# A change to a kernel

A Trainium2 kernel in raw Bass. Each change is traced through the code before it is run; then its result is given, and at the end why.

## The inputs

From the reference program:

~~~python
D_MODEL = 1024
BATCH = 1
SEQ = 256
DEPTH = 1
CHUNK = 64
EPS = 1e-6
ATTN_HEAD_DIM = 64
ATTN_WIDTH = D_MODEL // 2
ATTN_HEADS = ATTN_WIDTH // ATTN_HEAD_DIM
LEFT_CHUNKS = 8
BAND = (LEFT_CHUNKS + 1) * CHUNK
REL_CLIP = 128
N_REL = 2 * REL_CLIP + 1
DN_HEAD_DIM = 128
DN_WIDTH = D_MODEL - ATTN_WIDTH
DN_HEADS = DN_WIDTH // DN_HEAD_DIM
CONV_WIDTH = 4
MIX_WIDTH = ATTN_WIDTH + DN_WIDTH
IN_PROJ_WIDTH = 3 * ATTN_WIDTH + 4 * DN_WIDTH + 2 * DN_HEADS
PEER_HEADS = 8
PEER_KEY_DIM = 256
PEER_HALF = PEER_KEY_DIM // 2
N_KEYS = 128
N_EXPERTS = N_KEYS * N_KEYS
PEER_TOPK = 16
PEER_BLOCK = 128
HG_HEADS = 8
HG_DK = 128
HG_DV = 128
HG_KEY_WIDTH = HG_HEADS * HG_DK
HG_WIDTH = HG_HEADS * HG_DV
SB_HEADS = 16
SB_DH = 64
SB_WIDTH = SB_HEADS * SB_DH
SB_BLOCK = 128
FF_HIDDEN = (8 * D_MODEL + 3 * 256 - 1) // (3 * 256) * 256
IN_SPLITS = (HG_KEY_WIDTH, HG_KEY_WIDTH, HG_WIDTH, HG_WIDTH, SB_WIDTH, SB_WIDTH, SB_WIDTH, D_MODEL, D_MODEL)
IN_WIDTH = sum(IN_SPLITS)
def setup_inputs(seed=0):
    out = dict(first_inputs(seed))
    for name, value in second_inputs(seed + 1).items():
        if name != "x":
            out[name + "_2"] = value
    return out
def setup_inputs(seed=0):
    import zlib
    import numpy as np
    out = dict(_drawn_inputs(seed))
    spreads = {}
    factors = {'norm1_gain': 5.356,
     'attn_q_gain': 8.0,
     'attn_k_gain': 8.0,
     'attn_out_gain': 23.629,
     'dn_a_log': 3.118,
     'dn_out_gain': 7.685,
     'norm2_gain': 10.959,
     'peer_query_gain': 13.057,
     'norm1_gain_2': 3.928,
     'hg_out_norm_2': 107.8,
     'sb_q_norm_2': 40.235,
     'sb_k_norm_2': 36.854,
     'norm2_gain_2': 14.806}
    for name, (base, spread) in spreads.items():
        noise = np.random.default_rng([zlib.crc32(name.encode()), seed]).standard_normal(out[name].shape)
        drawn = base * np.exp(spread * noise) if base else spread * noise
        out[name] = jnp.asarray(drawn.astype(out[name].dtype))
    for name, factor in factors.items():
        out[name] = (out[name] * factor).astype(out[name].dtype)
    return out
~~~

## The kernel

This version passes the check below. Parts that the changes do not touch are left out, as marked.

~~~python
from contextlib import ExitStack
import concourse.bass as bass
from concourse import mybir
F32 = mybir.dt.float32
F32R = mybir.dt.float32r
U32 = mybir.dt.uint32
BF16 = mybir.dt.bfloat16
ALU = mybir.AluOpType
ACT = mybir.ActivationFunctionType
AX = mybir.AxisListType.X
P = 128
D = 1024
KT = D // P
S = 256
# ... lines 15 to 17 left out
SLOTS = 4
SLOT = 2048
# ... lines 20 to 22 left out
O_CONST = 0
# ... lines 24 to 28 left out
O_RING = O_W_LO + BUFFERS * UNIT
O_R = O_RING + SLOTS * SLOT
O_PICKS = O_R + P * S
O_ONE = O_PICKS + 3 * S + 640
O_ST = O_ONE + 2048
WORDS = O_ST + 1024
class Stream:
# ... lines 36 to 48 left out
    def words(self, n, first, count):
# ... lines 50 to 87 left out
class Pieces:
# ... lines 89 to 92 left out
    def __getitem__(self, key):
        _, k, tokens = key
        return self.piece(k)[:, k if k < 2 else (k + 2) % 4, tokens]
def build(nc, A, out):
    with ExitStack() as ctx:
        lead = ctx.enter_context(nc.sbuf_tensor("lead", [P, O_R], F32))
        mem = ctx.enter_context(nc.sbuf_tensor("mem", [P, WORDS - O_R], F32))
# ... lines 100 to 117 left out
        def at(off, *shape):
            n = 1
            for s in shape:
                n *= s
            v = lead[:, off:off + n] if off < O_R else mem[:, off - O_R:off - O_R + n]
            if len(shape) == 2:
                v = v.rearrange("p (a b) -> p a b", b=shape[1])
            elif len(shape) == 3:
                v = v.rearrange("p (a b c) -> p a b c", b=shape[1], c=shape[2])
            return v
        def wide(ap, n):
            return ap.unsqueeze(2).to_broadcast([ap.shape[0], ap.shape[1], n])
# ... lines 130 to 136 left out
        iota = at(O_CONST + 896, P)
# ... lines 138 to 145 left out
        def atr(off, *shape):
            n = shape[0] * (shape[1] if len(shape) > 1 else 1)
# ... lines 148 to 154 left out
            return v.rearrange("p (a b) -> p a b", b=shape[1]) if len(shape) == 2 else v
# ... lines 156 to 177 left out
        FF = A["w_ffn_out_2"].shape[1]
# ... lines 179 to 201 left out
        def split_hi(act, n, g, u, rounds):
# ... lines 203 to 205 left out
            act.copy(w_hi[g % BUFFERS], st.words(n, u * UNIT, UNIT)).then_inc(hi_ready, 1)
        def split_lo(dve, n, g, u, rounds):
            dve.wait_ge(hi_ready, rounds * (UPC * SLOTS) + (g + 1))
            dve.tensor_tensor(w_lo[g % BUFFERS], st.words(n, u * UNIT, UNIT), w_hi[g % BUFFERS].bitcast(F32),
                              ALU.subtract).then_inc(lo_ready, 1)
        def await_unit(pe, g, rounds):
            pe.wait_ge(lo_ready, rounds * (UPC * SLOTS) + (g + 1))
        def three(pe, o, lhs, rhs, start, stop, **kw):
            for i, (a, b) in enumerate(((0, 0), (0, 1), (1, 0))):
# ... lines 215 to 270 left out
        def transposes(pe, pairs):
            for o, i in pairs:
                last = pe.transpose(o, i, ident[0:i.shape[0], 0:i.shape[0]])
# ... lines 274 to 283 left out
        def turned_lo(dve, s_hi, s_lo, b0=0, o_hi=O_X_HI, o_lo=O_X_LO):
            for q in range(4):
                dve.wait_ge(s_hi, b0 + q + 1)
                hi, lo = (atr(o, KT * S)[:, q * 512:(q + 1) * 512] for o in (o_hi, o_lo))
                dve.tensor_tensor(lo, ps[:, b0 + q, :], hi.bitcast(F32), ALU.subtract).then_inc(s_lo, 1)
        x = at(O_R, TT, D)
        O_MODS = O_R + TT * D
# ... lines 291 to 293 left out
        c_wide = at(O_R + P * S + 776 + 3 * D, KT, P // 2)
# ... lines 295 to 309 left out
        O_FILL = O_R + P * S + 776
# ... lines 311 to 316 left out
        late_tiles = [at(O_R + (4 + i) * D, D) for i in range(KT)]
# ... lines 318 to 320 left out
        gate_turned = at(O_R + 4 * D, P)[0:KT]
# ... lines 322 to 354 left out
        def load_gate(eng, row):
            eng.wait_ge(s_grow, 16)
            eng.dma_start(row, gate_rows.to_broadcast([P, D])).then_inc(s_grow, 16)
# ... lines 358 to 366 left out
        class Norm:
# ... lines 368 to 389 left out
            def lo(self, dve, q):
                dve.wait_ge(self.s_hi, 2 * q + 2)
                ks = (2 * q, 2 * q + 1)
                if self.shift is None:
                    for k in ks:
                        dve.scalar_tensor_tensor(out=x_lo[:, k, :], in0=self.bank(k), scalar=self.scale[:, k:k + 1],
                                                 in1=x_hi[:, k, :].bitcast(F32), op0=ALU.mult,
                                                 op1=ALU.subtract).then_inc(self.s_lo, 1)
# ... lines 398 to 401 left out
                for k in ks:
                    dve.wait_ge(self.s_full, k + 1)
                    dve.tensor_tensor(x_lo[:, k, :], self.full[:, k, :], x_hi[:, k, :].bitcast(F32), ALU.subtract)\
# ... lines 405 to 407 left out
        class FirstNorm(Norm):
# ... lines 409 to 428 left out
            def low_part(self, dve, k):
                dve.wait_ge(self.s_hi, k + 1)
                dve.wait_ge(self.s_full, k + 1)
                dve.tensor_tensor(x_lo[:, k, :], self.full[:, k, :], x_hi[:, k, :].bitcast(F32), ALU.subtract)\
                    .then_inc(self.s_lo, 1)
        class Turn:
# ... lines 435 to 448 left out
            def lo(self, dve, q):
                dve.wait_ge(self.s_hi, q + 1)
                dve.tensor_tensor(self.pair(x_lo, q), ps[:, 4 + q, :], self.pair(x_hi, q).bitcast(F32), ALU.subtract)\
# ... lines 452 to 469 left out
        NREL = A["attn_rel_bias"].shape[2]
# ... lines 471 to 484 left out
        with nc.Block() as block:
            n0, g0 = n_in
            @block.sync
            def _(sp):
                sp.dma_start(c_row, A["c"].to_broadcast([P, D])).then_inc(s_c, 16)
# ... lines 490 to 492 left out
                for i, name in enumerate(("attn_q_gain", "attn_k_gain")):
                    for rows in (slice(0, DA), slice(DA, P)):
                        sp.dma_start(qk_gain[rows, i:i + 1], A[name].rearrange("l d -> d l")).then_inc(s_par, 16)
                sp.dma_start(att_gain, A["attn_out_gain"].to_broadcast([P, 512])).then_inc(s_par, 16)
# ... lines 497 to 502 left out
            def _(pool):
# ... lines 504 to 513 left out
                pool.iota(iota, pattern=[[1, P]], base=0, channel_multiplier=0,
# ... lines 515 to 585 left out
            def _(dve):
                def mods(k):
                    dve.wait_ge(landed[n_ada[k] % SLOTS], st.landed_value(n_ada[k]))
                    for i in range(2):
                        v = st.words(n_ada[k], i * D, D)
# ... lines 591 to 614 left out
                dve.tensor_tensor(ba_lo, w_ba, ba_hi.bitcast(F32), ALU.subtract)
# ... lines 616 to 628 left out
                def scaled(tt, first):
                    v = heads(tt, first)
                    dve.tensor_tensor(v, v, wide(tiny[:, 64 + 16 * tt + first:64 + 16 * tt + first + HA], DA), ALU.mult)
# ... lines 632 to 664 left out
            def _(act):
                act.dma_start(taps_rows, A["dn_conv_w"][0].rearrange("i (t c) -> (i t) c", c=P)).then_inc(s_taps, 16)
                act.dma_start(mod_bias, A["b_ada"]).then_inc(s_cols, 16)
                for i, name in enumerate(("norm1_gain", "norm2_gain", "norm1_gain_2", "norm2_gain_2")):
# ... lines 669 to 781 left out
        s_tr, s_ev_v, s_ev_a, s_sc, s_diff, s_exp, s_pt, s_ptv, s_o, s_on, s_osq, s_ostd, s_dv = (
# ... lines 783 to 786 left out
        s_gpre, s_ge, s_gl, s_g, s_gcm, s_ln, s_root = (sem("dn_" + n) for n in (
            "gate_sum", "gate_exp", "gate_ln", "gate", "cumulated", "norm_ln", "norm_roots"))
        with nc.Block() as block:
            @block.sync
            def _(sp):
                sp.dma_start(dn_par[:, 0:4], A["dn_a_log"].to_broadcast([P, 4])).then_inc(s_par_dn, 16)
                sp.dma_start(dn_par[:, 4:8], A["dn_dt_bias"].to_broadcast([P, 4])).then_inc(s_par_dn, 16)
                sp.dma_start(dn_gain, A["dn_out_gain"].to_broadcast([P, P])).then_inc(s_par_dn, 16)
# ... lines 795 to 803 left out
            def _(dve):
                step = Steps(dve, s_dv)
# ... lines 806 to 811 left out
                step(dve.tensor_tensor(by_tile(gc_), ab[:, :, 1, :], dn_par[:, 4:8].unsqueeze(1).to_broadcast([P, TT, HD]), ALU.add))
# ... lines 813 to 816 left out
                for half in range(2):
# ... lines 818 to 820 left out
                    for i, v in enumerate((ps[:, b0 + 2, :].rearrange("p (h t) -> p h t", t=P),
# ... lines 822 to 828 left out
                for b in range(6):
                    dve.wait_ge(s_pt, b + 1)
# ... lines 831 to 834 left out
                step(dve.scalar_tensor_tensor(out=by_tile(g_), in0=by_tile(tmp_), scalar=-1.0,
                                              in1=dn_par[:, 8:12].unsqueeze(1).to_broadcast([P, TT, HD]),
                                              op0=ALU.mult, op1=ALU.mult))
                step(dve.tensor_scalar(g_, g_, -110.0, None, ALU.max))
                dve.tensor_copy(g_wide, wide(g_, P)).then_inc(s_g, 1)
                dve.wait_ge(s_ge, 3)
# ... lines 841 to 845 left out
                for tt in range(TT):
                    dve.tensor_tensor(mix[:, tt, 0:512].rearrange("p (h d) -> p h d", d=DA),
                                      ps[:, 3 + tt, :].rearrange("p (h d) -> p h d", d=DA),
                                      wide(tiny[:, 112 + 8 * tt:120 + 8 * tt], DA), ALU.mult).then_inc(s_on, 1)
# ... lines 850 to 863 left out
            def _(act):
# ... lines 865 to 871 left out
                act.activation(tmp_, tmp_, ACT.Exp, scale=-1.0).then_inc(s_ge, 1)
                act.wait_ge(s_par_dn, 48)
                act.activation(dn_par[:, 8:12], dn_par[:, 0:4], ACT.Exp).then_inc(s_ge, 1)
                act.activation(by_tile(beta_), ab[:, :, 0, :], ACT.Exp, scale=-1.0).then_inc(s_ge, 1)
                for half in range(2):
                    act.wait_ge(s_diff, half + 1)
                    for hd in range(half * 4, half * 4 + 4):
                        b0, n = score_bank[half], hd % 4
                        for i, (a, b, v) in enumerate(((0, P, ps[:, b0 + 2, n * P:(n + 1) * P]),
# ... lines 881 to 888 left out
                act.wait_ge(s_ge, 1)
# ... lines 890 to 897 left out
                act.wait_ge(s_pt, 6)
# ... lines 899 to 904 left out
            def _(pe):
# ... lines 906 to 948 left out
                for b in range(6):
# ... lines 950 to 953 left out
                    transposes(pe, [(ps[:, prob_bank[b], j * P:(j + 1) * P],
                                     prob[:, (4 * b + j) // 3, (4 * b + j) % 3 * P:(4 * b + j) % 3 * P + P])
                                    for j in range(4)]).then_inc(s_pt, 1)
# ... lines 957 to 989 left out
        (s_zero, s_gbias, s_gexp, s_diff, s_dexp, s_beg, s_tk, s_kk, s_L, s_dv) = (sem("dn_" + n) for n in (
            "inverse_cleared", "gate_bias_loaded", "gate_exps", "differences", "decays", "beta_decay",
            "k_transposed", "grams", "lower", "steps"))
        with nc.Block() as block:
# ... lines 994 to 1027 left out
            def _(dve):
                step = Steps(dve, s_dv)
                step(dve.tensor_tensor(Dm, wide(gc_, P), gcB, ALU.subtract))
                dve.tensor_scalar(DT, Dm, -1.0, 0.0, ALU.mult, ALU.min).then_inc(s_diff, 1)
                dve.wait_ge(s_diff, 1)
                dve.tensor_tensor(egk_[:, 0:HD], gcB[:, 0:HD, P - 1], gc_[:, 0:HD], ALU.subtract)
# ... lines 1034 to 1037 left out
                step(dve.tensor_tensor(Dm, Dm, strict_low.unsqueeze(1).to_broadcast([P, U, P]), ALU.mult))
                step(dve.tensor_tensor(Dm, Dm, wide(beta_, P), ALU.mult))
# ... lines 1040 to 1045 left out
                dve.tensor_copy(T, unit_blocks.to_broadcast([P, U, HP]))
                dve.tensor_copy(TI, unit_blocks.to_broadcast([P, U, HP]))
# ... lines 1048 to 1070 left out
        (s_u, s_ue, s_uT, s_w, s_wT, s_st, s_ste, s_wS, s_vn, s_o, s_oe, s_std, s_dv) = (sem("delta_" + n) for n in (
            "u", "u0_copied", "u1_copied", "w", "w_copied", "state", "state_copied", "w_state", "v_new", "out",
            "out_sums", "out_std", "steps"))
        with nc.Block() as block:
# ... lines 1075 to 1078 left out
            def _(pool):
                for i in range(6):
# ... lines 1081 to 1084 left out
                    pool.tensor_tensor(Cm[i % 4], L, lev[:, i:i + 1, 0:HP].to_broadcast([P, U, HP]), ALU.mult)\
                        .then_inc(s_C, 1)
                for tt in range(TT):
                    z3 = zsil[:, tt, :].rearrange("p (h d) -> p h d", d=P)
                    one = pool.tensor_tensor(z3, z3, dn_gain.unsqueeze(1).to_broadcast([P, HD, P]), ALU.mult)
# ... lines 1090 to 1195 left out
            def _(dve):
                step = Steps(dve, s_dv)
                for i in range(6):
                    for a in range(2):
# ... lines 1200 to 1204 left out
                        dve.tensor_tensor(v, v, w, ALU.subtract)
                        v = half_columns(flat_half(TI, a), i, 1)
                        dve.tensor_tensor(v, v, half_columns(ps[:, 4 + a, 0:256], i, 1), ALU.subtract).then_inc(s_T, 1)
# ... lines 1208 to 1222 left out
                dve.tensor_tensor(vnew[:, HD:U, :], vnew[:, HD:U, :], ps[:, 4, :].rearrange("p (u t) -> p u t", t=P),
                                  ALU.subtract).then_inc(s_vn, 1)
# ... lines 1225 to 1323 left out
        acts = at(O_R, P, S)
        CLEAR = 83
        O_Q = O_R + CLEAR * S
# ... lines 1327 to 1343 left out
        assert O_M + 4608 <= O_R + P * S
        pickT = at(O_PICKS, 3, S)
        (s_ld, s_qa, s_qv, s_sq, s_std, s_qn, s_kt, s_kto, s_t, s_tv, s_ta, s_sc, s_scv, s_sca, s_dv) = (
# ... lines 1347 to 1350 left out
        with nc.Block() as block:
# ... lines 1352 to 1355 left out
            def _(sp):
                sp.dma_start(x_spill, at(O_R, TT * D)).then_inc(s_sp, 16)
                sp.dma_start(keys[:, 0, :], A["peer_sub_keys_1"][0]).then_inc(s_ld, 16)
                sp.dma_start(keys[:, 1, :], A["peer_sub_keys_2"][0]).then_inc(s_ld, 16)
                sp.dma_start(q_gain, A["peer_query_gain"].to_broadcast([P, KD])).then_inc(s_ld, 16)
# ... lines 1361 to 1388 left out
                        pe.wait_ge(s_ta, 4)
                    for j in range(4):
                        u = 4 * b + j
                        mm = pe.matmul(ps[:, b, j * P:(j + 1) * P], qT[:, u % 16, u // 16 * P:(u // 16 + 1) * P],
                                       keysT[:, u % 2, :], start=True, stop=True)
                    mm.then_inc(s_sc, 1)
            @block.vector
            def _(dve):
                step = Steps(dve, s_dv)
                def scale(c):
                    dve.wait_ge(s_std, c + 1)
                    inv = tiny[:, 64 + 4 * c:68 + 4 * c]
                    step(dve.reciprocal(inv, tiny[:, 32 + 4 * c:36 + 4 * c]))
                    for i in range(4):
                        tt, hd = i // 2, 2 * c + i % 2
                        v = qrows[:, tt, hd * KD:(hd + 1) * KD]
                        one = dve.scalar_tensor_tensor(out=v, in0=v, scalar=inv[:, i:i + 1], in1=q_gain,
                                                       op0=ALU.mult, op1=ALU.mult)
                    one.then_inc(s_qn, 1)
                def beside(c, u):
                    if c == 1 and u == 6:
                        dve.wait_ge(s_ld, 48)
                    if c and u == 7:
                        scale(c - 1)
                norm_los(dve, norm2, n_query)
                split_groups(dve, split_lo, 3, n_query, 4, lambda c: dve.tensor_copy(
                    qrows[:, 0, c * 512:(c + 1) * 512], ps[:, c % 2 * 4, :]).then_inc(s_qv, 1), beside, AHEAD)
                dve.wait_ge(s_kt, 1)
                dve.tensor_copy(keysT, ps[:, 6, 0:256].rearrange("p (a n) -> p a n", n=P)).then_inc(s_kto, 1)
                scale(3)
                for b in range(0, 8, 2):
                    dve.wait_ge(s_t, b + 1)
                    dve.tensor_copy(qT[:, 2 * b:2 * b + 2, :], ps[:, b, :].rearrange("p (a t) -> p a t", t=S)).then_inc(s_tv, 1)
                for b in range(0, 8, 2):
                    dve.wait_ge(s_sc, b + 1)
                    dve.tensor_copy(score[:, 4 * b:4 * b + 4, :], ps[:, b, :].rearrange("p (a t) -> p a t", t=P)).then_inc(s_scv, 1)
            @block.scalar
            def _(act):
                def roots(c):
                    act.wait_ge(s_qa, c + 1)
                    act.wait_ge(s_qv, c + 1)
                    for i in range(4):
                        tt, hd, n = i // 2, 2 * c + i % 2, 4 * c + i
                        act.activation(at(O_Q - 4096 + n * KD, KD), qrows[:, tt, hd * KD:(hd + 1) * KD], ACT.Square,
                                       accum_out=tiny[:, n:n + 1]).then_inc(s_sq, 1)
                    act.wait_ge(s_sq, 4 * c + 4)
                    act.activation(tiny[:, 32 + 4 * c:36 + 4 * c], tiny[:, 4 * c:4 * c + 4], ACT.Sqrt, bias=eps,
                                   scale=1.0 / KD).then_inc(s_std, 1)
                def beside(c, u):
                    if c and u == 6:
                        roots(c - 1)
                norm_his(act, norm2, n_query)
                split_groups(act, split_hi, 4, n_query, 4, lambda c: act.copy(
                    qrows[:, 1, c * 512:(c + 1) * 512], ps[:, c % 2 * 4 + 1, :]).then_inc(s_qa, 1), beside, AHEAD)
                roots(3)
                for b in range(1, 8, 2):
                    act.wait_ge(s_t, b + 1)
                    act.copy(qT[:, 2 * b:2 * b + 2, :], ps[:, b, :].rearrange("p (a t) -> p a t", t=S)).then_inc(s_ta, 1)
                for b in range(1, 8, 2):
                    act.wait_ge(s_sc, b + 1)
                    act.copy(score[:, 4 * b:4 * b + 4, :], ps[:, b, :].rearrange("p (a t) -> p a t", t=P)).then_inc(s_sca, 1)
        query_sems = retired()
        GT = 4
        NB4 = S // GT
        GATE0 = 20
        BT = 2 * GT
        NB8 = S // BT
# ... lines 1456 to 1472 stand in the diff
        n0, g0 = n_down
        DG = P // 4
        n1, g1 = n_up
        (s_xsum, s_xsq, s_ld, s_rd0, s_rd1, s_pr, s_ah, s_al, s_rows, s_udv) = (sem("up_" + n) for n in (
            "x_rows", "x_squares", "x_loaded", "acts_loaded0", "acts_loaded1", "weights", "weights_hi", "weights_lo",
            "rows_done", "steps"))
        s_rd = (s_rd0, s_rd1)
        s_late, s_gate, s_gt, s_gtc, s_grow = (sem(n) for n in (
            "late_tiles_loaded", "gate_column", "gate_turned", "gate_turned_out", "gate2_row"))
        x_back = at(O_R + TT * D, TT, D)
        got = [at(o, 1024) for o in (O_ONE, O_ST)]
        UG = P // 4
        expert_sems = retired()
        a_hi, a_lo = ([atr(first, 1024)] + [atr(rest + q % 2 * 1024, 1024) for q in range(1, UG)]
                      for first, rest in ((O_ONE + 1024, O_X_HI), (O_PICKS, O_X_LO)))
        with nc.Block() as block:
# ... lines 1489 to 1495 stand in the diff
            def _(sp):
                st.issue(sp, n_up[0] + 24)
                sp.wait_ge(s_pr, 12)
                for i in range(KT):
                    load_late(sp, i)
                    st.issue(sp, n_up[0] + 26 + 2 * i)
                st.issue(sp, n_in2a[0])
                sp.wait_ge(s_pr, 10)
                sp.dma_start(at(O_R + TT * D, TT * D), x_spill).then_inc(s_ld, 16)
                st.issue(sp, n_in2a[0] + SLOTS)
            @block.tensor
            def _(pe):
                def gates(n):
                    pe.wait_ge(s_o1, n + 1)
                    pe.wait_ge(s_o2, n + 1)
                    if n >= 2:
                        pe.wait_ge(s_ge, 2 * n - 2)
# ... lines 1513 to 1520 stand in the diff
                    if c >= 2:
                        pe.wait_ge(s_G, c - 1)
                    for k in range(KT):
                        u = KT * c + k
                        await_unit(pe, g0 + u, 0)
                        parts = [w[(g0 + u) % BUFFERS] for w in (w_hi, w_lo)]
                        for m in range(4):
                            ms = slice(m * P, (m + 1) * P)
                            for i, (a, b) in enumerate(((0, 0), (0, 1), (1, 0))):
                                mm = pe.matmul(ps[:, c % 2 * 2 + m // 2, m % 2 * S:(m % 2 + 1) * S], parts[a][:, ms],
                                               (x_hi, x_lo)[b][:, k, :], start=k == 0 and i == 0 and m % 2 == 0,
                                               stop=k == KT - 1 and i == 2, skip_group_check=True)
                        mm.then_inc(unit_used, 1)
                        if u == KT * GATE0 - 2:
                            pe.wait_ge(s_gn, 1)
                            transposes(pe, [(psf[:, 2048 + (i * TT + tt) * P:2048 + (i * TT + tt + 1) * P],
                                             pickT[:, i, tt * P:(tt + 1) * P])
                                            for i in range(3) for tt in range(TT)]).then_inc(s_t, 1)
                        if u in slot_of:
                            gates(slot_of[u])
                def half(i, tt):
                    tile, c = divmod(i, 2)
                    q = tile // 4
                    ts = slice(tile % 4 * S + tt * P, tile % 4 * S + (tt + 1) * P)
                    return three(pe, ps[:, 4 + 2 * tt + c, :], [v[q][:, ts] for v in (a_hi, a_lo)],
                                 [w[(g1 + i) % BUFFERS] for w in (w_hi, w_lo)], tile == 0, tile == P - 1)
                pe.wait_ge(s_ge, NB4)
                for i in range(2 * P - 4):
                    if i % 8 == 0:
                        pe.wait_ge(s_al, i // 8 + 1)
                    await_unit(pe, g1 + i, 0)
                    half(i, 0)
                    half(i, 1).then_inc(unit_used, 1)
                    if i == 8 * 29:
                        pe.wait_ge(s_gate, 1)
                        transposes(pe, [(ps[0:KT, 0, 0:P], mod_cols[:, 5 * KT:6 * KT])]).then_inc(s_gt, 1)
                for i in range(2 * P - 4, 2 * P):
                    await_unit(pe, g1 + i, 0)
                    mm = half(i, 0)
                mm.then_inc(s_rows, 1)
                for i in range(2 * P - 4, 2 * P):
                    half(i, 1).then_inc(unit_used, 1)
            @block.scalar
            def _(act):
                def gelu(c):
                    act.wait_ge(unit_used, used_value(g0 + KT * c + 7))
                    if c:
                        act.wait_ge(s_st, 16 * c)
                    act.activation(staged, psf[:, c % 2 * 1024:(c % 2 + 1) * 1024], ACT.Gelu).then_inc(s_G, 1)
                def store(c):
                    act.wait_ge(s_G, c + 1)
                    act.dma_start(act_spill[:, c * 1024:(c + 1) * 1024], staged).then_inc(s_st, 16)
                def load_acts(q):
                    if q >= 2:
                        act.wait_ge(s_al, q - 1)
                    act.dma_start(got[q % 2], act_spill[:, q * 1024:(q + 1) * 1024]).then_inc(s_rd[q % 2], 16)
                def weights_hi(q):
                    act.wait_ge(s_pr, q + 1)
                    if q >= 2:
                        act.wait_ge(unit_used, used_value(g1 + 8 * q - 9))
                    act.copy(a_hi[q], got[q % 2]).then_inc(s_ah, 1)
                def gate_out(b):
                    act.wait_ge(s_gm, b + 1)
                    act.copy(G[:, :, b * GT:(b + 1) * GT],
                             ps[:, 4 + b % 4, :].rearrange("p (t i) -> p i t", i=P)).then_inc(s_ge, 1)
                for u in range(KT * DG):
                    split_hi(act, n0 + u // UPC, g0 + u, u % UPC, 0)
                    if u % 8 == 3 and u > 8:
                        gelu(u // 8 - 1)
                    if u % 8 == 4 and u > 8:
                        store(u // 8 - 1)
                    if u == KT * GATE0 - 5:
                        act.wait_ge(s_route, 1)
                        act.activation(pickT[:, 2, :], pickT[:, 2, :], ACT.Exp).then_inc(s_e, 1)
                    if u - 5 in slot_of:
# ... lines 1596 to 1602 stand in the diff
                for i in range(3):
                    split_hi(act, n1, g1 + i, i, 0)
                gelu(DG - 1)
                store(DG - 1)
                for i in range(3, 2 * P):
                    split_hi(act, n1 + i // UPC, g1 + i, i % UPC, 0)
                    q = i // 8
                    if i == 3:
                        act.wait_ge(s_st, 16 * DG)
                        load_acts(1)
                    if i % 8 == (3 if q else 6) and q + 1 < UG:
                        weights_hi(q + 1)
                    if i % 8 == 7 and q + 2 < UG:
                        load_acts(q + 2)
                load_roots(act)
                norm_roots(act, h, x, s_xsq, s_xsum)
            @block.vector
            def _(dve):
                step = Steps(dve, s_dv)
                u32 = lambda ap: ap.bitcast(U32)
                def top16(values, top, where, rows):
                    for r in rows:
                        one = dve.max(top[:, r, 0:8], values[:, r, :])
                        yield
                    step(one)
                    for r in rows:
                        one = dve.max_index(u32(where[:, r, 0:8]), top[:, r, 0:8], values[:, r, :])
                        yield
                    step(one)
                    for r in rows:
                        one = dve.match_replace(values[:, r, :], top[:, r, 0:8], values[:, r, :], -3.0e38)
                        yield
                    step(one)
                    for r in rows:
                        one = dve.max(top[:, r, 8:16], values[:, r, :])
                        yield
                    step(one)
                    for r in rows:
                        one = dve.max_index(u32(where[:, r, 8:16]), top[:, r, 8:16], values[:, r, :])
                        yield
                    step(one)
                def routing():
                    yield from top16(score, best, best_at, range(TT * 2 * NH))
                    step(dve.tensor_copy(best_ix, u32(best_at)))
                    yield
                    for tt in range(TT):
                        for hd in range(NH):
                            a = best[:, tt * 16 + 2 * hd, :]
                            b = best[:, tt * 16 + 2 * hd + 1, :]
                            one = dve.tensor_tensor(cand[:, tt * NH + hd, :].rearrange("p (a b) -> p a b", b=TOP), wide(a, TOP),
                                                    b.unsqueeze(1).to_broadcast([P, TOP, TOP]), ALU.add)
                            yield
                    step(one)
                    yield from top16(cand, picked, picked_at, range(TT * NH))
                    for tt in range(TT):
                        at_ = u32(at(O_V + 1792 + tt * P, P))
                        step(dve.tensor_scalar(u32(part_u[:, 0, :]), at_, 4, None, ALU.logical_shift_right))
                        step(dve.tensor_scalar(u32(part_u[:, 1, :]), at_, 15, None, ALU.bitwise_and))
                        step(dve.tensor_copy(part_of, u32(part_u)))
                        yield
                        eq = at(O_M, P, TOP)
                        for half in range(2):
                            step(dve.tensor_tensor(eq, wide(part_of[:, half, :], TOP),
                                                   iota[:, 0:TOP].unsqueeze(1).to_broadcast([P, P, TOP]), ALU.is_equal))
                            for _ in range(5):
                                yield
                            for hd in range(NH):
                                e3 = eq[:, hd * TOP:(hd + 1) * TOP, :]
                                ix = best_ix[:, tt * 16 + 2 * hd + half, :]
                                one = dve.tensor_tensor(e3, e3, ix.unsqueeze(1).to_broadcast([P, TOP, TOP]), ALU.mult)
                                yield
                            step(one)
                            step(dve.tensor_reduce(pickT[:, half, tt * P:(tt + 1) * P], eq, AX, ALU.add))
                            for _ in range(5):
                                yield
                        pk = picked[:, tt * NH:(tt + 1) * NH, :]
                        step(dve.tensor_tensor(pickT[:, 2, tt * P:(tt + 1) * P].rearrange("p (h j) -> p h j", j=TOP), pk,
                                               pk[:, :, 0:1].to_broadcast([P, NH, TOP]), ALU.subtract))
                    dve.drain().then_inc(s_route, 1)
                def gate_parts():
                    dve.wait_ge(s_t, 1)
                    gate = psf[:, 2048 + 2 * S:2048 + 3 * S]
                    dve.tensor_copy(key_of.rearrange("p a b -> p (a b)"), psf[:, 2048:2048 + 2 * S])
                    step(dve.tensor_copy(gate_part[:, 0, :], gate))
# ... lines 1687 to 1710 stand in the diff
                    if u == KT * GATE0 - 6:
                        for _ in route:
                            pass
                    if u == KT * GATE0 - 3:
                        dve.wait_ge(s_e, 1)
                        g3 = pickT[:, 2, :].rearrange("p (a j) -> p a j", j=TOP)
                        step(dve.tensor_reduce(tiny[:, 0:16], g3, AX, ALU.add))
                        step(dve.reciprocal(tiny[:, 16:32], tiny[:, 0:16]))
                        dve.tensor_tensor(g3, g3, wide(tiny[:, 16:32], TOP), ALU.mult).then_inc(s_gn, 1)
                    if u == KT * GATE0:
                        gate_parts()
# ... lines 1722 to 1743 stand in the diff
                    if i % 8 == (1 if q else 5) and q + 1 < UG:
                        weights(q + 1)
                    if i % 8 == (5 if q else 7) and q + 1 < UG:
                        weights_lo(q + 1)
                    if i % 8 == 7 and 20 <= q < 20 + KT:
                        late_mod(dve, q - 20)
                    if i == 8 * 28 + 4:
                        gates = mod_cols[:, 5 * KT:6 * KT]
                        dve.wait_ge(s_mod, 4 * KT)
                        dve.tensor_tensor(gates, gates, mod_bias[:, 5 * KT:6 * KT], ALU.add).then_inc(s_gate, 1)
                    if i == 8 * 29 + 4:
                        dve.wait_ge(s_gt, 1)
                        dve.tensor_copy(gate_turned, ps[0:KT, 0, 0:P]).then_inc(s_gtc, 1)
                dve.wait_ge(s_ld, 16)
                dve.wait_ge(s_grow, 32)
                for tt in range(TT):
                    if tt == 0:
                        dve.wait_ge(s_rows, 1)
                    else:
                        dve.wait_ge(unit_used, used_value(g1 + 2 * P - 1))
                    step(dve.tensor_tensor(x[:, tt, :], psf[:, 2048 + tt * D:2048 + (tt + 1) * D], gate2, ALU.mult))
                    dve.tensor_tensor(x[:, tt, :], x[:, tt, :], x_back[:, tt, :], ALU.add).then_inc(s_xsum, 1)
        O_F = O_R + TT * D
        qfT = at(O_F, 16, S)
        O_P2 = O_F + 16 * S
        N_P2 = 7 * D
        p2 = at(O_P2, TT, N_P2)
        O_W = O_P2 + TT * N_P2
        norm3 = Norm("norm1_2", h, x, gain_cols[:, 2, :])
        HH = 8
        NB = HH * S
        Z = [at(o, HH, S) for o in (O_W, O_W + NB, O_W + 2 * NB, O_W + 6 * NB + 128)]
        ZB = len(Z)
        cum = Z[0]
        kx = at(O_W + 3 * NB, HH, S)
        sT = at(O_W + 4 * NB, 2 * HH, P)
        cross = at(O_W + 5 * NB, HH, P)
        lev = at(O_W + 5 * NB + HH * P, 7, P)
        logits = at(O_W + 5 * NB + HH * P + 7 * P, P)[0:16]
        O_L = O_W + 6 * NB
        lbT = at(O_L, 6, HH)
        qk_col = at(O_L + 48, 3, 16)[0:64]
        hg_col = at(O_L + 96, HH)
        sq = [at(O_L + 128 + NB + i * D, D) for i in range(2)]
        assert O_L + 128 + 2 * NB <= WORDS
        q3, f3 = qfT[:, 0:HH, :], qfT[:, HH:2 * HH, :]
        SD = 64
        std2 = tiny[:, 64:128]
        GH = 4
        GROUPS = D // SD // GH
        GW = GH * SD
        qkT = [at(O_W + i * 2 * GH * S, 2 * GH, S)[0:SD] for i in range(2)]
        O_ZT = O_W + 2 * 2 * GH * S
        zT, spl = ([at(O_ZT + (2 * n + i) * GH * 384, GH, 384) for i in range(2)] for n in range(2))
        assert O_ZT + 4 * GH * 384 <= O_W + 5 * NB
        mixed = at(O_W, TT, D)
        n0, g0 = n_in2a
        G_V, G_H, G_S, G_END = 4, 6, 14, 18
        P2_BLOCK = [0, 1] + list(range(4, 10)) + [2, 3] + list(range(10, 14))
        V_H, V_S, V_W, V_END = (KT * c for c in (G_H, G_S, G_END, G_END + 2))
        norm_hg = Norm("hg_out", p2[:, :, 0:D], None, hg_col, bank0=0)
        (s_bank_v, s_bank_a, s_par, s_lv, s_lt, s_lm, s_le, s_sg, s_f, s_kx, s_ln, s_scan, s_zero) = (
            sem("proj2_" + n) for n in (
                "bank_out_dve", "bank_out_act", "params", "level_steps", "logits_transposed", "logits_shifted",
                "logits_exp", "sigmoids", "forget", "inputs", "log_forget", "cumulated", "scores_zero"))
        s_lb = sem("proj2_logits_out")
        (s_d, s_e, s_z, s_m, s_p, s_dv, s_cross, s_o, s_oc, s_osq, s_ostd, s_oinv, s_gate) = (
# ... lines 1811 to 1813 left out
        (s_col, s_sq, s_sum, s_std, s_rstd, s_qkn, s_tr, s_ev_v, s_ev_a, s_sc, s_zc, s_abs, s_exp, s_sln, s_sp, s_r, s_df,
         s_w, s_wm, s_h, s_hc, s_sig) = (
            sem("stick_" + n) for n in (
                "gain_columns", "qk_squares", "qk_sums", "qk_std", "qk_inverse_std", "qk_normed", "transposed", "qkT_dve",
                "qkT_act", "scores", "scores_copied", "abs", "exp", "ln", "softplus", "sums_after", "log_weights",
                "weights", "weights_masked", "heads", "heads_copied", "mix_gates"))
        with nc.Block() as block:
# ... lines 1821 to 1823 left out
            def _(sp):
                sp.dma_start(logits, A["lb_logits_2"].rearrange("l (k p) -> (l k) p", p=P)).then_inc(s_par, 16)
                sp.dma_start(hg_col, A["hg_out_norm_2"]).then_inc(s_par, 16)
                for i, name in enumerate(("sb_q_norm_2", "sb_k_norm_2")):
# ... lines 1828 to 1835 left out
            def _(pe):
# ... lines 1837 to 1887 left out
                def turn(j):
# ... lines 1889 to 1897 left out
                    for b in range(4):
                        pairs = []
                        for u in (2 * b, 2 * b + 1):
                            col = (2 + u // GH) * D + j * GW + u % GH * SD
                            pairs += [(ps[0:SD, 4 + b, (u % 2) * S + tt * P:(u % 2) * S + (tt + 1) * P],
                                       p2[:, tt, col:col + SD]) for tt in range(TT)]
                        transposes(pe, pairs).then_inc(s_tr, 1)
# ... lines 1905 to 2010 left out
            def _(dve):
                step = Steps(dve, s_dv)
                def unit(v):
                    split_lo(dve, n0 + v // UPC, g0 + v, v % UPC, 0)
                def inputs(u):
                    if u == 6:
# ... lines 2017 to 2020 left out
                        step(dve.tensor_tensor(lbT[:, 0, :], lbT[:, 0, :], lbT[:, 2, :], ALU.subtract))
                        dve.tensor_tensor(lbT[:, 1, :], lbT[:, 1, :], lbT[:, 2, :], ALU.subtract).then_inc(s_lm, 1)
# ... lines 2023 to 2039 left out
                    elif u == 14:
                        dve.wait_ge(s_kx, 1)
                        dve.wait_ge(s_ln, 1)
                        for hd in range(HH):
                            one = dve.tensor_tensor_scan(f3[:, hd, :], ones[:, 0:1].to_broadcast([P, S]), cum[:, hd, :], 0.0,
                                                         ALU.mult, ALU.add)
                        one.then_inc(s_scan, 1)
                def exponents(i, part):
# ... lines 2048 to 2053 left out
                    ref = c[:, :, 0, s_ - 1:s_].to_broadcast([P, NB // (2 * s_), s_])
                    if part == 0:
                        dve.tensor_tensor(e[:, :, 1, :], c[:, :, 1, :], ref, ALU.subtract).then_inc(s_d, 1)
                    else:
                        dve.tensor_tensor(e[:, :, 0, :], ref, c[:, :, 0, :], ALU.subtract).then_inc(s_d, 1)
                def scale(i, part):
                    e, q, k = (halves(v, 1 << i) for v in (Z[i % ZB], q3, kx))
                    if part == 0:
# ... lines 2062 to 2065 left out
                def take(i):
                    dve.wait_ge(s_m, i + 1)
                    if i == 0:
                        dve.wait_ge(s_zero, 1)
                        step(dve.copy_predicated(sT, ident.bitcast(U32).unsqueeze(1).to_broadcast([P, 2 * HH, P]),
                                                 psf[:, 2048:4096].rearrange("p (u t) -> p u t", t=P)))
                    else:
# ... lines 2073 to 2075 left out
                        step(dve.copy_predicated(later(sT), mask.unsqueeze(1).to_broadcast([P, 2 * HH, P // (2 * s_), s_]),
# ... lines 2077 to 2088 left out
                def normed(i):
                    tt, half = i % 2, i // 2
                    v = p2[:, tt, (2 + half) * D:(3 + half) * D].rearrange("p (h d) -> p h d", d=SD)
                    dve.tensor_tensor(v, v, wide(std2[:, 32 * tt + 16 * half:32 * tt + 16 * half + 16], SD), ALU.mult)\
# ... lines 2093 to 2110 left out
                def softplus(j):
# ... lines 2112 to 2114 left out
                    for c in (0, S):
                        one = dve.tensor_tensor(v[:, :, c:c + P], v[:, :, c:c + P],
                                                strict_up.unsqueeze(1).to_broadcast([P, GH, P]), ALU.mult)
                    one.then_inc(s_sp, 1)
                def log_weights(j):
                    dve.wait_ge(s_r, j + 1)
                    v = zT[j % 2]
                    step(dve.tensor_tensor(v, v, ps[:, 4:8, 0:384], ALU.subtract))
                    dve.tensor_scalar(v, v, 0.0, None, ALU.min).then_inc(s_df, 1)
                def mask(j):
                    dve.wait_ge(s_w, j + 1)
                    for c in (0, S):
                        v = zT[j % 2][:, :, c:c + P]
                        one = dve.tensor_tensor(v, v, strict_up.unsqueeze(1).to_broadcast([P, GH, P]), ALU.mult)
# ... lines 2129 to 2133 left out
                def gated():
# ... lines 2135 to 2162 left out
                for v in range(V_S, V_W):
# ... lines 2164 to 2179 left out
                    elif s == 11:
                        gated()
# ... lines 2182 to 2230 left out
            def _(act):
# ... lines 2232 to 2287 left out
                def weights(j):
                    act.wait_ge(s_df, j + 1)
                    act.activation(zT[j % 2], zT[j % 2], ACT.Exp).then_inc(s_w, 1)
# ... lines 2291 to 2313 left out
                for v in range(V_S, V_W):
# ... lines 2315 to 2341 left out
                    elif s == 19:
                        weights(0)
# ... lines 2344 to 2347 left out
                    elif s == 27:
                        exp_part(2)
                        weights(1)
# ... lines 2351 to 2360 left out
                for v in range(V_W + 4, V_END):
                    s = v - V_S
                    if s == 36:
                        size(3)
                        exp_part(3)
                        weights(2)
# ... lines 2367 to 2369 left out
                    elif s == 44:
                        weights(3)
# ... lines 2372 to 2395 left out
        with nc.Block() as block:
# ... lines 2397 to 2452 left out
            def _(dve):
# ... lines 2454 to 2466 left out
                def low_part(c):
                    t, n, _ = tiles(c)
                    dve.wait_ge(s_fh, c - GA + 1)
                    dve.tensor_tensor(ff_lo.piece(t), ff[:, t:t + n, :], ff_hi.piece(t).bitcast(F32),
                                      ALU.subtract).then_inc(s_fl, 1)
# ... lines 2472 to 2493 left out
def kernel(**inputs):
# ... lines 2495 to 2499 left out
    for name in NAMES:
# ... lines 2501 to 2516 left out
        A[name] = nc.dram_tensor(f"in_{name}", a.shape, mybir.dt.from_np(a.dtype), kind="ExternalInput").ap()
# ... lines 2518 to 2521 left out
~~~

## The check

Each version is built for the chip and then run in the instruction-level simulator with its race detector on. The run must end, and the outputs must be finite and agree with the reference within bounds. A version can fail by a data race, a semaphore race, a deadlock, NaN or inf, wrong values, a read of memory that it has not written, or a refusal by the build. The simulator fills memory that was never written with NaN and refuses most reads of bytes that still belong to an earlier tile.

## Change 1, to the kernel above

~~~diff
--- before.py
+++ after.py
@@ -1456,17 +1456,16 @@
         slot_of = {8 * GATE0 + 1 + 11 * n // 4: n for n in range(NB8)}
         staged = at(O_ST, 1024)
         G = at(O_R, P, S)
-        def half_words(v, *shape):
-            v = v.bitcast(BF16)
-            return v.rearrange("p (a b) -> p a b", b=shape[1]) if len(shape) == 2 else v
-        iota8 = half_words(at(O_ONE, 512), P, BT)
-        keys1 = [G[:, :, S - 8:S - 4].bitcast(BF16), half_words(at(O_ONE + 512, 512), P, BT)]
-        gated_hi = [G[:, :, S - 4:S].bitcast(BF16), half_words(at(O_ONE + 1024, 512), P, BT)]
-        gated_mid = half_words(at(O_ONE + 1536, 512), P, BT)
-        gated_lo = half_words(at(O_PICKS + S, 512), P, BT)
+        def pairs(words):
+            return words.bitcast(BF16).rearrange("p (a e b) -> p a e b", e=P, b=2)
+        key_pairs = at(O_PICKS, P).bitcast(BF16).rearrange("p (e b) -> p e b", b=2)
+        key_pairs = key_pairs.unsqueeze(1).to_broadcast([P, BT // 2, P, 2])
+        plain = G[:, :, S - 4:S].bitcast(BF16).rearrange("p e (a b) -> p a e b", b=2)
+        keys1 = [pairs(at(O_ONE + 512 * i, 512)) for i in range(2)]
+        gated = [pairs(at(o, 512)) for o in (O_ONE + 1024, O_ONE + 1536, O_PICKS + S)]
         gate_rest = at(O_PICKS, S)
-        key_of = half_words(at(O_PICKS + 3 * S, S), 2, S)
-        gate_part = half_words(at(O_PICKS + 4 * S, 3 * S // 2), 3, S)
+        key_of = at(O_PICKS + 3 * S, S).bitcast(BF16).rearrange("p (a b) -> p a b", b=S)
+        gate_part = at(O_PICKS + 4 * S, 3 * S // 2).bitcast(BF16).rearrange("p (a b) -> p a b", b=S)
         (s_G, s_st, s_route, s_dv, s_e, s_gn, s_t, s_pt, s_o1, s_o2, s_gm, s_ge) = (sem("experts_" + n) for n in (
             "gelu", "acts_stored", "routed", "steps", "exp", "normed", "picks_transposed", "key_numbers", "onehot1",
             "gated_parts", "gate_product", "gate_out"))
@@ -1489,7 +1488,6 @@
             @block.gpsimd
             def _(pool):
                 nc.clear_and_free_semaphores(query_sems)
-                pool.tensor_copy(iota8, iota.unsqueeze(2).to_broadcast([P, P, BT])).then_inc(s_pt, 1)
                 store_gate(pool)
                 load_gate(pool, gate2)
             @block.sync
@@ -1513,8 +1511,9 @@
                     for j in range(BT):
                         b = 2 * n + j // GT
                         o = ps[:, 4 + b % 4, j % GT * P:(j % GT + 1) * P]
-                        for i, part in enumerate((gated_hi[n % 2], gated_mid, gated_lo)):
-                            mm = pe.matmul(o, keys1[n % 2][:, :, j], part[:, :, j], start=i == 0, stop=i == 2)
+                        for i, part in enumerate(gated):
+                            mm = pe.matmul(o, keys1[n % 2][:, j // 2, :, j % 2], part[:, j // 2, :, j % 2],
+                                           start=i == 0, stop=i == 2)
                         if j % GT == GT - 1:
                             mm.then_inc(s_gm, 1)
                 for c in range(DG):
@@ -1596,7 +1595,7 @@
                         gate_out(2 * slot_of[u - 5])
                     if u - 6 in slot_of:
                         gate_out(2 * slot_of[u - 6] + 1)
-                    if u == KT * DG - 3:
+                    if u == KT * DG - 5:
                         act.wait_ge(s_gm, NB4)
                         load_acts(0)
                 weights_hi(0)
@@ -1687,24 +1686,31 @@
                     step(dve.tensor_tensor(gate_rest, gate, gate_part[:, 0, :], ALU.subtract))
                     step(dve.tensor_copy(gate_part[:, 1, :], gate_rest))
                     step(dve.tensor_tensor(gate_part[:, 2, :], gate_rest, gate_part[:, 1, :], ALU.subtract))
-                    dve.wait_ge(s_pt, 1)
+                    step(dve.tensor_copy(at(O_PICKS, P).bitcast(BF16).rearrange("p (e b) -> p e b", b=2), wide(iota, 2)))
                 def tokens(v, n):
-                    return v[:, n * BT:(n + 1) * BT].unsqueeze(1).to_broadcast([P, P, BT])
+                    return v[:, n * BT:(n + 1) * BT].rearrange("p (a b) -> p a b", b=2).unsqueeze(2)                        .to_broadcast([P, BT // 2, P, 2])
                 def onehots(n):
                     if n >= 2:
                         dve.wait_ge(s_gm, 2 * n - 2)
-                    dve.tensor_tensor(keys1[n % 2], iota8, tokens(key_of[:, 0, :], n), ALU.is_equal).then_inc(s_o1, 1)
+                    dve.tensor_tensor(keys1[n % 2], key_pairs, tokens(key_of[:, 0, :], n), ALU.is_equal).then_inc(s_o1, 1)
+                    if n >= 1:
+                        dve.wait_ge(s_o2, n)
                     step.done += 1
-                    dve.tensor_tensor(gated_hi[n % 2], iota8, tokens(key_of[:, 1, :], n), ALU.is_equal).then_inc(s_dv, 1)
+                    dve.tensor_tensor(plain, key_pairs, tokens(key_of[:, 1, :], n), ALU.is_equal).then_inc(s_dv, 1)
                     return step.done
-                def gate_low(n, made, i, out):
-                    if i == 1:
-                        dve.wait_ge(s_dv, made)
-                        if n >= 1:
-                            dve.wait_ge(s_gm, 2 * n)
-                    return dve.tensor_tensor(out, gated_hi[n % 2], tokens(gate_part[:, i, :], n), ALU.mult)
+                def gated_keys(n, i):
+                    return dve.tensor_tensor(gated[i], plain, tokens(gate_part[:, i, :], n), ALU.mult)
+                def weights(q):
+                    dve.wait_ge(s_rd[q % 2], 16 * (q // 2 + 1))
+                    dve.tensor_tensor(got[q % 2], got[q % 2], at(O_R + q * 1024, 1024), ALU.mult).then_inc(s_pr, 1)
+                def weights_lo(q):
+                    dve.wait_ge(s_ah, q + 1)
+                    dve.tensor_tensor(a_lo[q], got[q % 2], a_hi[q].bitcast(F32), ALU.subtract).then_inc(s_al, 1)
                 route = routing()
                 for u in range(KT * DG):
+                    if u == KT * DG - 1:
+                        dve.wait_ge(s_ge, NB4)
+                        weights(0)
                     split_lo(dve, n0 + u // UPC, g0 + u, u % UPC, 0)
                     for _ in range(3 if u % 4 == 3 else 2):
                         next(route, None)
@@ -1722,22 +1728,17 @@
                     if u in slot_of:
                         made = onehots(slot_of[u])
                     if u - 1 in slot_of:
-                        gate_low(slot_of[u - 1], made, 1, gated_mid)
+                        n = slot_of[u - 1]
+                        dve.wait_ge(s_dv, made)
+                        if n >= 1:
+                            dve.wait_ge(s_gm, 2 * n)
+                        gated_keys(n, 0)
+                        gated_keys(n, 1)
                     if u - 2 in slot_of:
-                        n = slot_of[u - 2]
-                        gate_low(n, made, 2, gated_lo)
-                        gate_low(n, made, 0, gated_hi[n % 2]).then_inc(s_o2, 1)
+                        gated_keys(slot_of[u - 2], 2).then_inc(s_o2, 1)
+                weights_lo(0)
                 step = Steps(dve, s_udv)
-                def weights(q):
-                    dve.wait_ge(s_rd[q % 2], 16 * (q // 2 + 1))
-                    dve.tensor_tensor(got[q % 2], got[q % 2], at(O_R + q * 1024, 1024), ALU.mult).then_inc(s_pr, 1)
-                def weights_lo(q):
-                    dve.wait_ge(s_ah, q + 1)
-                    dve.tensor_tensor(a_lo[q], got[q % 2], a_hi[q].bitcast(F32), ALU.subtract).then_inc(s_al, 1)
-                dve.wait_ge(s_ge, NB4)
-                weights(0)
                 split_lo(dve, n1, g1, 0, 0)
-                weights_lo(0)
                 for i in range(1, 2 * P):
                     split_lo(dve, n1 + i // UPC, g1 + i, i % UPC, 0)
                     q = i // 8
~~~

### Trace

1. The diff, in order.
   - Views: `iota8`, the two `gated_hi`, `gated_mid` and `gated_lo` go. In come `key_pairs` (O_PICKS, 128 words), one `plain` (`G[:, :, 252:256]`), `keys1` (O_ONE, O_ONE+512) and `gated` (O_ONE+1024, O_ONE+1536, O_PICKS+256). Shapes become [P, 4, 128, 2]. `key_of` and `gate_part` keep their addresses.
   - Pool: the `iota8` copy and its `s_pt` increment go.
   - PE `gates`: operands are indexed `[:, j // 2, :, j % 2]`.
   - ACT: `load_acts(0)` moves from u = 253 to u = 251.
   - DVE `gate_parts`: the `s_pt` wait becomes a stepped write of `key_pairs`.
   - DVE `onehots`: writes `plain`, with a new wait on `s_o2`. `gate_low` becomes `gated_keys`.
   - DVE: `weights(0)` moves to u = 255, and `weights_lo(0)` to just after the loop.
   - DVE at u-1: parts 0 and 1 are made. At u-2: part 2 is made, with the `s_o2` increment.

2. Views and bounds. `O_PICKS` has 3*256+640 = 1408 words. `key_pairs` takes words 0..127, `gated[2]` 256..767, `key_of` 768..1023 and `gate_part` 1024..1407. `gate_rest` takes 0..255 and so overlaps `key_pairs`. Its last read is `step(dve.tensor_tensor(gate_part[:, 2, :], gate_rest, ...))`, and the `key_pairs` copy follows that step. The PE transposes of `pickT` are finished at `dve.wait_ge(s_t, 1)`. The copied numbers 0..127 are exact in bf16. This place closes.

3. Is each new operand legal? `plain` splits 8 bf16 as (a b), which gives steps 2, 512 and 1 with counts 4, 128 and 2. `tokens` gives 4, 128 (step 0) and 2. Each has three dims beside the partition. The Trainium skill's page on DVE scalar operands and state names the `tensor_tensor` layout as three 3-D patterns, and its SBUF page takes the partitions from dim 0 alone, so three free dims fit. All operands are in SBUF at 2-byte-aligned starts. The matmul reads 128 columns with step 2 inside `keys1` and `gated`. Token index 2a+b matches `j // 2`, `j % 2`.

4. Pool and `s_pt`. The only printed wait on `s_pt` in this phase was the removed one, so no wait is left without its increment. `key_pairs` now has its own writer on DVE before the first `onehots`: `gate_parts()` runs at u = 160 and the first slot is u = 161.

5. Slots by hand. `slot_of = {8 * GATE0 + 1 + 11 * n // 4: n ...}` with GATE0 = 20 is 161 + (11n)//4:
   - n = 0: 161
   - n = 1: 161 + 2 = 163
   - n = 2: 161 + 5 = 166
   - n = 3: 169
   - n = 4: 172
   - n = 5: 161 + 13 = 174
   - n = 31: 161 + 85 = 246

   Most gaps are 3, but the gap from n = 0 to n = 1 is 2, and so is the gap from n = 4 to n = 5.

6. DVE first trip, u = 161. `onehots(0)` skips both waits, writes `keys1[0]` (s_o1 = 1), writes `plain` and increments `s_dv`. At u = 162, `u - 1 in slot_of` gives n = 0, so `dve.wait_ge(s_dv, made)` is met by the `plain` write, and `gated[0]` and `gated[1]` are written. s_o2 is still 0.

7. DVE at u = 163. Both `u in slot_of` (n = 1) and `u - 2 in slot_of` (n = 0) hold. Which branch comes first? The printed order is:
   - `if u in slot_of:` / `made = onehots(slot_of[u])`
   - `if u - 1 in slot_of:`
   - `if u - 2 in slot_of:` / `gated_keys(slot_of[u - 2], 2).then_inc(s_o2, 1)`

   `onehots(1)` is therefore issued first. It writes `keys1[1]` (s_o1 = 2), and then `if n >= 1: dve.wait_ge(s_o2, n)` requires s_o2 >= 1.

8. Can anything else raise `s_o2` to 1? Its one increment in the changed code is the one on `gated_keys(..., 2)`. For n = 0 that instruction stands behind the wait, in the same DVE stream and the same trip u = 163. PE only waits on it (`pe.wait_ge(s_o2, n + 1)`), and the ACT lines and the Pool and SP lines of this block do not touch it. Does the trip at u = 162 contain part 2? No, it contains only `gated_keys(n, 0)` and `gated_keys(n, 1)`. DVE waits for an increment of its own later instruction, so the wait is never met.

9. Did the earlier version escape this? There `onehots(1)` wrote `gated_hi[1]` while part 2 of n = 0 read `gated_hi[0]`. With two buffers no wait on `s_o2` was needed, and the same branch order was harmless. The single `plain` makes the wait necessary, and at a gap of 2 the wait precedes its increment.

10. Effect on the others. PE after u = 161 runs `gates(0)`: s_o1 >= 1 is met, but s_o2 >= 1 is not. PE stops with unit 161 as its last used unit. ACT runs out of free weight buffers or stops at `act.wait_ge(s_gm, b + 1)` for b = 0 at u = 166. Every compute stream of the block is blocked.

11. Could something fail before u = 163? Gate banks 4 to 7 hold the transposed picks, and `gate_parts` reads them. `gates(0)` would write bank 4 only after s_o1, which follows those reads. `plain` lies in G over old routing scratch, and the routing generator is exhausted at u = 154 (`for _ in route: pass`). Nothing earlier fails.

12. The tail, briefly. `load_acts(0)` at u = 251 waits for s_gm = 64, so the PE reads of `keys1` are done before `got[0]` is overwritten. PE would supply that after slot 246, with s_o2 coming from DVE at u = 248, ahead of ACT's 251. `gelu(30)` has waited for s_st = 480, so chunk 0 is in DRAM.

13. `weights(0)` at u = 255 waits for s_ge = 64, which `gate_out(63)` gives at ACT u = 252. It also waits for s_rd0 = 16, from the load at 251. It precedes ACT's `weights_hi(0)`, which needs s_pr = 1, and `weights_lo(0)` follows on s_ah = 1. There is no cycle. `a_lo[0]` overwrites `gated[2]` only after s_gm = 64, by way of s_ge. The last `gate_out(63)` writes the columns of `plain` after s_gm = 64, which needs s_o2 = 32, so all reads of `plain` are done. The tail closes.

14. Weighing. The one fault found does not depend on the schedule: at u = 163 DVE waits for s_o2 >= 1 while the only instruction that raises it is next in its own stream. The tail moves, the new views and the removed Pool copy all close. The forecast is a deadlock at the second gate slot.

Verdict before the run: it deadlocks (chance of passing: 2 in 100).

### Result

The version deadlocked.

~~~text
DeadlockException: Deadlock detected!
simulate(): machine quiescent with 47 timeline(s) still parked — deadlock:
  core 0 I-10088: parked on SemWait { wait: SyncWait { sync_type: semaphore, id: 106, ant_name: Some("unit_used"), wait_mode: sem_ge_imm, wait_value: Some(271), wait_reg: None }, receive_overhead_ns: 8 }
  core 0 I-11911: parked on SemWait { wait: SyncWait { sync_type: semaphore, id: 127, ant_name: Some("experts_gated_parts"), wait_mode: sem_ge_imm, wait_value: Some(1), wait_reg: None }, receive_overhead_ns: 7 }
  core 0 I-19010: parked on SemWait { wait: SyncWait { sync_type: semaphore, id: 105, ant_name: Some("lo_ready"), wait_mode: sem_ge_reg, wait_value: None, wait_reg: Some("SP_tmp_3367") }, receive_overhead_ns: 0 }
  core 0 I-3345: parked on SemWait { wait: SyncWait { sync_type: semaphore, id: 143, ant_name: Some("gate_turned_out"), wait_mode: sem_ge_imm, wait_value: Some(1), wait_reg: None }, receive_overhead_ns: 8 }
[cut]
~~~

## Trying a fix

Steps 7 and 8 found it. I-11911 waits for experts_gated_parts (`s_o2`) at 1, as both `onehots(1)` and PE's `gates(0)` do; the cut message does not say which. Part 2 must be issued before the next `onehots`; buffering `plain` again would undo the change.

~~~diff
--- before.py
+++ after.py
@@ -1726,4 +1726,6 @@
                     if u == KT * GATE0:
                         gate_parts()
+                    if u - 2 in slot_of:
+                        gated_keys(slot_of[u - 2], 2).then_inc(s_o2, 1)
                     if u in slot_of:
                         made = onehots(slot_of[u])
@@ -1735,6 +1737,4 @@
                         gated_keys(n, 0)
                         gated_keys(n, 1)
-                    if u - 2 in slot_of:
-                        gated_keys(slot_of[u - 2], 2).then_inc(s_o2, 1)
                 weights_lo(0)
                 step = Steps(dve, s_udv)
~~~

At u = 163 part 2 of slot 0 now reads the old `plain` and raises `s_o2` before `onehots(1)` waits for it. At u = 164 the wait for s_gm = 2 can be met, because PE has all three parts of slot 0. Every gap is at least 2, so the same order serves all slots, and no count changes. What remains is the risk of a hidden fault in the moved tail or the new views, which the deadlocked run never reached. Chance of passing: 88 in 100.

The patched version passed the check.

The pass confirms that, with part 2 issued first, `onehots` no longer waits on an increment behind it; the patched version was not run on a chip. This cures the fault and gives up no part of the change. Buffering `plain` again would have undone only the move to one buffer, not the paired layout or the moved tail. The forecast's "the new views, which the deadlocked run never reached" is too wide: `gate_parts` and `onehots(0)` wrote `key_pairs`, `keys1[0]` and `plain` before u = 163.

## Why change 1 failed

The rule comes from the code: a wait cannot be met by an instruction behind it in its own stream. Two `gated_hi` buffers, with no wait on `s_o2` in DVE, kept the old branch order harmless. A chip would hang as well (not run); the Trainium skill's page on debugging hangs names unsatisfiable waits as a cause, and its PSUM page makes the VectorE queue strict FIFO.

The trace in hindsight. The forecast was right and by the right cause; steps 5, 7 and 8 decided it. Recounted: slots 161, 163, 166, 169, 172, 174 and 246; `load_acts(0)` at u = 251; `s_gm` 64 and `s_st` 480. All stand.

Step 11 is false in "Gate banks 4 to 7 hold the transposed picks": six blocks of 128 words from word 2048 end at 2816, so they fill bank 4 and half of bank 5. Its conclusion holds, since `s_o1` follows the reads in `gate_parts`. Step 14 is loose in "next in its own stream": the write of `plain` for slot 1 stands between the wait and part 2. Part 2 is still behind the wait, so the verdict holds.

The pass of the patched version bears out the conclusions of steps 2, 3, 12 and 13 for the checker. The deciding steps rest on printed lines. The waiting done by `step` in step 2 and the free weight buffers in step 10 rest on left-out lines (`Steps`, and the lines at the top of `split_hi`).

To carry over. When two buffers become one and a wait for the last reader is added, run the loop at the smallest distance between two slots. Where the awaited increment comes from the same stream, check that it is issued before the wait, in that trip or an earlier one.
